# A change to a kernel

A Trainium2 kernel in raw Bass. Each change is traced through the code before it is run; then its result is given, and at the end why.

## The inputs

From the reference program:

~~~python
D_MODEL = 1024
BATCH = 1
SEQ = 1024
DEPTH = 2
DEC_BATCH = 8
DEC_SEQ = 1
PAST_LEN = 4096
PAGE_SIZE = 128
HEAD_DIM = 64
N_Q_HEADS = 8
N_KV_HEADS = 2
Q_PER_KV = N_Q_HEADS // N_KV_HEADS
ATTN_DIM = N_Q_HEADS * HEAD_DIM
KV_DIM = N_KV_HEADS * HEAD_DIM
CONV_GROUPS = 8
CONV_DIM = CONV_GROUPS * HEAD_DIM
MIX_DIM = ATTN_DIM + CONV_DIM
IN_DIM = ATTN_DIM + 2 * KV_DIM + 3 * CONV_DIM
WINDOW = 128
ATTN_BLOCK = 128
CONV_K = 3
ROPE_THETA = 10000.0
N_GROUPS = 4
EXPERTS_PER_GROUP = 8
N_EXPERTS = N_GROUPS * EXPERTS_PER_GROUP
TOP_K = 2
D_EXPERT = 512
MOE_BLOCK = 256
LN_EPS = 1e-5
DEEPNORM_ALPHA = (2 * DEPTH) ** 0.25
DEEPNORM_BETA = (8 * DEPTH) ** -0.25
kernel_name = 'hymba_swa_sinkconv_hmoe_step'
_drawn_inputs = setup_inputs
def setup_inputs(seed: int = 0) -> dict:
    key = jax.random.key(seed)
    ks = jax.random.split(key, 20)
    def nrm(k, shape, scale):
        return jax.random.normal(k, shape, jnp.float32) * scale
    buf = min(WINDOW, PAST_LEN)
    return {
        'x_prompt': nrm(ks[0], (BATCH, SEQ, D_MODEL), 1.0),
        'x_sample': nrm(ks[1], (DEC_BATCH, DEC_SEQ, D_MODEL), 1.0),
        'cache_k_win': nrm(ks[2], (DEPTH, DEC_BATCH, buf, N_KV_HEADS, HEAD_DIM), 1.0),
        'cache_v_win': nrm(ks[3], (DEPTH, DEC_BATCH, buf, N_KV_HEADS, HEAD_DIM), 1.0),
        'state_conv': nrm(ks[4], (DEPTH, DEC_BATCH, CONV_K - 1, CONV_DIM), 1.0),
        'w_in': nrm(ks[5], (DEPTH, D_MODEL, IN_DIM), D_MODEL ** -0.5),
        'w_o': nrm(ks[6], (DEPTH, MIX_DIM, D_MODEL), MIX_DIM ** -0.5 * DEEPNORM_BETA),
        'attn_sinks': nrm(ks[7], (DEPTH, N_Q_HEADS), 0.5),
        'conv_w': nrm(ks[8], (DEPTH, CONV_K, CONV_DIM), CONV_K ** -0.5),
        'ln1_g': 1.0 + nrm(ks[9], (DEPTH, D_MODEL), 0.02),
        'ln1_b': nrm(ks[10], (DEPTH, D_MODEL), 0.02),
        'w_router_group': nrm(ks[11], (DEPTH, D_MODEL, N_GROUPS), D_MODEL ** -0.5),
        'b_router_group': nrm(ks[12], (DEPTH, N_GROUPS), 0.01),
        'w_router_expert': nrm(ks[13], (DEPTH, D_MODEL, N_EXPERTS), D_MODEL ** -0.5),
        'b_router_expert': nrm(ks[14], (DEPTH, N_EXPERTS), 0.01),
        'w_gate': nrm(ks[15], (DEPTH, N_EXPERTS, D_MODEL, D_EXPERT), D_MODEL ** -0.5),
        'w_up': nrm(ks[16], (DEPTH, N_EXPERTS, D_MODEL, D_EXPERT), D_MODEL ** -0.5),
        'w_down': nrm(ks[17], (DEPTH, N_EXPERTS, D_EXPERT, D_MODEL), D_EXPERT ** -0.5 * DEEPNORM_BETA),
        'ln2_g': 1.0 + nrm(ks[18], (DEPTH, D_MODEL), 0.02),
        'ln2_b': nrm(ks[19], (DEPTH, D_MODEL), 0.02),
    }
def setup_inputs(seed=0):
    import zlib
    import numpy as np
    out = dict(_drawn_inputs(seed))
    spreads = {}
    factors = {'attn_sinks': 42.527, 'b_router_expert': 16.948, 'b_router_group': 8.0}
    for name, (base, spread) in spreads.items():
        noise = np.random.default_rng([zlib.crc32(name.encode()), seed]).standard_normal(out[name].shape)
        drawn = base * np.exp(spread * noise) if base else spread * noise
        out[name] = __import__('jax').numpy.asarray(drawn.astype(out[name].dtype))
    for name, factor in factors.items():
        out[name] = (out[name] * factor).astype(out[name].dtype)
    return out
~~~

## The kernel

This version passes the check below. Parts that the changes do not touch are left out, as marked.

~~~python
from contextlib import ExitStack, contextmanager
import numpy as np
import concourse.bass as bass
from concourse import mybir
F32 = mybir.dt.float32
I32 = mybir.dt.int32
ALU = mybir.AluOpType
ACT = mybir.ActivationFunctionType
AX = mybir.AxisListType
P = 128
DM = 1024
KD = DM // P
# ... lines 13 to 15 left out
T = SEQ + NS
NB = SEQ // P
NT = NB + 1
HD, NH, NKV = 64, 8, 2
QPK = NH // NKV
NG, NE_G = 4, 8
NE = NG * NE_G
DE = 512
FD = DE // P
NR = NG + NE
CG = 4
NTILE = 6 + 3 * CG
# ... lines 28 to 37 stand in the diff
BY_POOL = ("xg_in0", "xg_in1", "sc_out0", "sc_out1", "ov_x", "ov_sc")
SKIP = 1 << 20
PAST = 4096
def settle(eng, passed):
    eng.sem_inc(passed, 1)
class Steps:
    def __init__(self, eng, sem, passed=None):
        self.eng, self.sem, self.base, self.n, self.passed = eng, sem, 0, 0, passed
# ... lines 46 to 52 left out
    def link(self, ins):
        self.mark(ins)
        self.wait()
    @contextmanager
    def loop(self, count, per):
        base, n = self.base, self.n
        if self.passed is not None:
            settle(self.eng, self.passed)
        with self.eng.Fori(0, count) as i:
            self.base, self.n = base + n + i * per, 0
            yield i
            assert self.n == per, self.n
        self.base, self.n = base, n + count * per
def build(nc, a):
    ctx = ExitStack()
    with ctx:
        def sb(name, shape, dt=F32):
            return ctx.enter_context(nc.sbuf_tensor(name, shape, dt))
        def sem(name):
            return ctx.enter_context(nc.semaphore(name))
        def ds(i, n):
            return bass.ds(i, n)
        ident = sb("ident", [P, P])
# ... lines 76 to 78 left out
        iota = sb("iota", [P, P])
# ... lines 80 to 82 left out
        rank_desc = sb("rank_desc", [P, NE])
# ... lines 84 to 98 left out
        inv = sb("inv", [P, 3, NBLK])
        gidx = sb("gidx", [P, NBLK], I32)
        sidx = sb("sidx", [P, NBLK], I32)
        gcol = sb("gcol", [P, 2], I32)
        scol = sb("scol", [P, 2], I32)
        rki = sb("rki", [P, 2 * NT + NE], I32)
# ... lines 105 to 110 stand in the diff
        sm = sb("sm", [P, 2, 5, QPK])
        rl = sb("rl", [P, NH])
# ... lines 113 to 116 left out
        arena = sb("arena", [P, 39800])
        def at(off, *shape, parts=P):
            n = int(np.prod(shape))
            v = arena[0:parts, off:off + n]
            if len(shape) == 2:
                return v.rearrange("p (a b) -> p a b", a=shape[0])
            if len(shape) == 4:
                return v.rearrange("p (a b c d) -> p a b c d", a=shape[0], b=shape[1], c=shape[2])
            if len(shape) == 3:
                return v.rearrange("p (a b c) -> p a b c", a=shape[0], b=shape[1])
            return v
# ... lines 128 to 156 left out
        vS = at(38776, NS, P)
        rt = [at(33040 + 288 * n, NT, NE) for n in range(10)]
# ... lines 159 to 173 stand in the diff
        x2 = at(16448, 2, DM)
        def t2_of(t, rows):
            return t2[0:rows, ds(t, 1), :].rearrange("p a d -> p (a d)")
        ps = ctx.enter_context(nc.psum_tensor("ps", [P, 8, 512], F32))
        s = {n: sem(n) for n in (
# ... lines 179 to 181 left out
            "s_mm", "sm_ready", "p_ready", "pt_mm", "pt_ev", "pv_mm", "o_norm", "ot_mm", "ot_ev", "wo_in",
            "wo_mm", "xr_in0", "xr_in1", "ln_stat", "ln_rstd", "ln_hat", "ln_scaled", "ln_add", "x1_ready",
            "x1_out0", "x1_out1", "x1t_mm", "x1t_a", "x1t_d", "rt_mm", "lg_ev", "lnp_in", "smp_in",
# ... lines 185 to 191 stand in the diff
        N_CONST = 19
        block = ctx.enter_context(nc.Block())
        SIGNALS = {
            "sync": (
                "const_in", "copied", "ident_in", "l2_in0", "l2_in1", "lnp_in", "ov_w", "small_out", "smp_in", "state_in", "w_in0",
# ... lines 197 to 210 stand in the diff
            "gpsimd": (
# ... lines 212 to 214 left out
        def raise_to_base(eng, name):
            for n in SIGNALS[name]:
                eng.sem_inc(s[n], BASE)
        @block.sync
        def _(sp):
# ... lines 220 to 252 left out
            with sp.Fori(0, DEPTH) as l:
# ... lines 254 to 293 left out
                             ).then_inc(s["small_out"], 16)
# ... lines 295 to 309 stand in the diff
                sp.wait_ge(s["small_out"], BASE + 16 * 7 * (l + 1))
                settle(sp, s["sp_passed"])
# ... lines 312 to 318 stand in the diff
                sp.wait_ge(s["rt_mm"], BASE + NT * (l + 1))
                settle(sp, s["sp_passed"])
                sp.wait_ge(s["x1_out0"], BASE + 16 * 5 * (l + 1))
# ... lines 322 to 335 stand in the diff
                    sp.wait_ge(s["dn_mm"], BASE + NE * (l + 1) + 2)
                    settle(sp, s["sp_passed"])
                    with sp.Fori(0, OVER) as o:
                        sp.wait_ge(s["ov_dn"], BASE + OVER * l + o)
# ... lines 340 to 386 left out
        def _(pe):
            raise_to_base(pe, "tensor")
            mm = nc.tensor.matmul
            tr = nc.tensor.transpose
            pe.sem_inc(s["xt_mm"], 2)
            pe.sem_inc(s["proj_mm"], 6)
            pe.sem_inc(s["wo_mm"], 2)
            pe.sem_inc(s["gu_mm"], 4)
            pe.sem_inc(s["dn_mm"], 2)
# ... lines 396 to 414 left out
            with pe.Fori(0, DEPTH) as l:
# ... lines 416 to 547 left out
                for b in range(NS):
                    last = mm(ps[0:64, 0, 0:P + 1], qz[:, b * 64:(b + 1) * 64], kTs[:, b, :],
# ... lines 550 to 578 left out
                mm(ps[:, 5, 0:NE], ones[:], rt[6][:, 0, :], start=True, stop=True).then_inc(s["rk_c"], 1)
                for i in range(2 * NT):
                    if i % NT == 0:
                        pe.wait_ge(s["rk_r"], BASE + 2 * l + i // NT + 1)
# ... lines 583 to 637 stand in the diff
                    pe.wait_ge(s["y_d"], BASE + NE * (l + 1))
                    settle(pe, s["pe_passed"])
                    with pe.Fori(0, OVER) as o:
                        n = OVER * l + o
                        pe.wait_ge(s["ov_xin"], BASE + n + 1)
                        for k in range(KD):
                            last = tr(ps[:, k // 4, (k % 4) * P:(k % 4 + 1) * P], xg_by_row[0][:, k], ident[:])
                        last.then_inc(s["ov_xt"], 1)
                        pe.wait_ge(s["ov_xa"], BASE + n + 1)
                        pe.wait_ge(s["ov_w"], BASE + 48 * (n + 1))
                        for f in range(FD):
                            for w, bank in ((wg, 2), (wu, 4)):
                                for k in range(KD):
                                    last = mm(ps[:, bank, f * P:(f + 1) * P], w[0][:, k, f * P:(f + 1) * P],
                                              xgT[:, 0, k], start=(k == 0), stop=(k == KD - 1))
                        last.then_inc(s["ov_gu"], 1)
# ... lines 654 to 660 stand in the diff
                    pe.sem_inc(s["ov_xt"], OVER)
                    pe.sem_inc(s["ov_gu"], OVER)
                    pe.sem_inc(s["ov_dn"], OVER)
# ... lines 664 to 671 left out
        def _(act):
            raise_to_base(act, "scalar")
            act.sem_inc(s["xt_a"], 2)
            act.sem_inc(s["act_ev"], 6)
# ... lines 676 to 686 left out
            with act.Fori(0, DEPTH) as l:
# ... lines 688 to 719 left out
                def normed(b, rows):
                    m = NT * l + b
                    act.wait_ge(s["ln_rstd"], BASE + m + 1)
                    nc.scalar.activation(t1[0:rows], t1[0:rows], ACT.Identity, bias=rstd[0:rows, 0, 1:2],
                                         scale=rstd[0:rows, 0, 0:1]).then_inc(s["ln_hat"], 1)
# ... lines 725 to 758 left out
                x1t_evict(8, NS)
# ... lines 760 to 800 stand in the diff
                        act.wait_ge(s["ov_xt"], BASE + n + 1)
# ... lines 802 to 808 stand in the diff
                    act.sem_inc(s["ov_silu"], OVER)
                def normed2(t, slot, rows):
                    act.wait_ge(s["l2_rstd"], BASE + NT * l + t + 1)
                    nc.scalar.activation(t2_of(t, rows), t2_of(t, rows), ACT.Identity,
                                         bias=rstd[0:rows, slot, 1:2], scale=rstd[0:rows, slot, 0:1]
                                         ).then_inc(s["l2_hat"], 1)
# ... lines 815 to 825 left out
        def _(dve):
            raise_to_base(dve, "vector")
            v = nc.vector
            step = Steps(dve, s["dve_step"])
            dve.sem_inc(s["xt_d"], 2)
            dve.sem_inc(s["h_ready"], 4)
            v.memset(ones[:], 1.0).then_inc(s["init"], 1)
            v.memset(mhalf[:], -0.5).then_inc(s["init"], 1)
            v.memset(kwin[:], 0.0).then_inc(s["init"], 1)
            v.memset(vnat[:], 0.0).then_inc(s["init"], 1)
            v.memset(logits[:], 0.0).then_inc(s["init"], 1)
            v.memset(over_f[:], 0.0).then_inc(s["init"], 1)
# ... lines 838 to 856 left out
            with step.loop(DEPTH, STEPS_LAYER) as l:
                for r in range(5):
                    for ch in range(NCH):
                        i = NCH * r + ch
                        cols = slice(ch * CH, (ch + 1) * CH)
# ... lines 862 to 887 left out
                    v.tensor_tensor(gTg[:, SEQ:T], accs, bbuf[:, SEQ:T], ALU.mult).then_inc(s["conv_done"], 1)
# ... lines 889 to 1000 left out
                def op(ins):
                    step.link(ins)
                def tt(out, in0, in1, o):
                    step.link(v.tensor_tensor(out, in0, in1, o))
                def ts(out, in0, c1, c2, o1, o2=ALU.bypass):
                    step.link(v.tensor_scalar(out, in0, c1, c2, o1, o2))
# ... lines 1007 to 1010 left out
                L, E, tmp, M, before, total, g7, prod, r9 = rt[0], (rt[1], rt[2]), rt[3], rt[4], rt[5], rt[6], rt[7], rt[8], rt[9]
# ... lines 1012 to 1035 left out
                v.tensor_tensor(total[:, 0], before[:, NT - 1], M[:, NT - 1], ALU.add).then_inc(s["rk_m"], 1)
                dve.wait_ge(s["rk_exp"], BASE + l + 1)
                op(v.tensor_reduce(r9[:, :, 6], g7[:, :, 0:4], AX.X, ALU.add))
                ts(r9[:, :, 7], g7[:, :, 8], 1.0, None, ALU.add)
                tt(r9[:, :, 6], r9[:, :, 6], r9[:, :, 7], ALU.mult)
                gate = rk[:, 0]
# ... lines 1042 to 1052 stand in the diff
                   iota[0:1, 0:OVER].unsqueeze(2).broadcast_to([1, OVER, NE]), ALU.is_le)
                op(v.tensor_reduce(over_f[:, 0:OVER], over_cmp[:], AX.X, ALU.add))
                ts(over_f[:, 0:OVER], over_f[:, 0:OVER], float(NE - 1), None, ALU.min)
                op(v.tensor_copy(over_f[:, OVER:OVER + 1], ovs[0:1, 1, NE - 1:NE]))
                op(v.tensor_copy(over_f[:, OVER + 1:OVER + 2], over_f[:, OVER + 2:OVER + 3]))
# ... lines 1058 to 1081 stand in the diff
                    op(v.scalar_tensor_tensor(col[:, c], valid[:], -1.0, col[:, c], ALU.add, ALU.add))
                for k in range(2):
# ... lines 1084 to 1089 left out
                    for q, w in ((2, gate), (1, kscale), (0, tokens1)):
                        ins = v.tensor_tensor(block_of[:, c, q * NBLK:(q + 1) * NBLK], in_block,
# ... lines 1092 to 1095 left out
                dve.wait_ge(s["rk_inv"], BASE + l + 1)
                op(v.tensor_copy(inv[:].rearrange("p q n -> p (q n)"), ps[:, 0, 0:3 * NBLK]))
                skip, row = prod[:, 0:2, :].rearrange("p a b -> p (a b)")[:, 0:NBLK], tmp[:, 0:2, :].rearrange("p a b -> p (a b)")[:, 0:NBLK]
                ts(skip, inv[:, 0], 0.0, float(SKIP), ALU.is_equal, ALU.mult)
                op(v.scalar_tensor_tensor(row, inv[:, 0], -1.0, skip, ALU.add, ALU.add))
# ... lines 1101 to 1149 stand in the diff
                with dve.Else():
                    dve.sem_inc(s["ov_h"], OVER)
                    dve.sem_inc(s["ov_y"], OVER)
                def add2(t, slot, rows, turn):
                    m = NT * l + t
                    dve.wait_ge(s[f"l2_in{slot}"], BASE + 48 * ((5 - slot) * l + turn + 1))
# ... lines 1156 to 1158 left out
                    v.tensor_tensor(tv, tv, l2in[0:rows, slot, DM:2 * DM], ALU.add).then_inc(s["l2_add"], 1)
# ... lines 1160 to 1182 left out
        def _(pool):
# ... lines 1184 to 1194 left out
            with step.loop(DEPTH, STEPS_POOL) as l:
                for r in range(5):
                    for ch in range(NCH):
                        cols = slice(ch * CH, (ch + 1) * CH)
# ... lines 1199 to 1237 left out
                pool.sem_inc(s["smp_q"], 1)
# ... lines 1239 to 1245 left out
                inverse1(6, P)
# ... lines 1247 to 1290 stand in the diff
                    for slot in range(2):
# ... lines 1292 to 1294 left out
                    with pool.Fori(0, OVER) as o:
                        n = OVER * l + o
                        sent = 16 * (OVER * before + o + 1)
                        pool.wait_ge(s["ov_xt"], BASE + n)
# ... lines 1299 to 1303 left out
                        g.indirect_dma_start(out=xg[:, 0], out_offset=None, in_=a["xs1"],
                                             in_offset=bass.IndirectOffsetOnAxis(ap=gcol[:, 0:1], axis=0),
# ... lines 1306 to 1310 left out
                        g.indirect_dma_start(out=a["ytok"].rearrange("k t d -> (k t) d"),
                                             out_offset=bass.IndirectOffsetOnAxis(ap=scol[:, 0:1], axis=0),
# ... lines 1313 to 1339 left out
def kernel(**inputs):
# ... lines 1341 to 1344 left out
    L = DEPTH
    f32 = _np.float32
    A, KV, C = NH * HD, NKV * HD, CG * P
    cols = [_np.arange(A, A + KV)]
# ... lines 1349 to 1351 left out
    at_b, at_c, at_h = A + 2 * KV, A + 2 * KV + C, A + 2 * KV + 2 * C
# ... lines 1353 to 1401 left out
    for name, v in arrays.items():
        feed[f"in_{name}"] = v = _np.ascontiguousarray(v)
        aps[name] = nc.dram_tensor(f"in_{name}", v.shape, mybir.dt.from_np(v.dtype), kind="ExternalInput").ap()
    for name, shape in outs.items():
        aps[name] = nc.dram_tensor(f"out_{name}", shape, F32, kind="ExternalOutput").ap()
    aps["xs1"] = nc.dram_tensor("xs1", (T, DM), F32).ap()
    aps["ytok"] = nc.dram_tensor("ytok", (2, T, DM), F32).ap()
# ... lines 1409 to 1421 left out
~~~

## The check

Each version is built for the chip and then run in the instruction-level simulator with its race detector on. The run must end, and the outputs must be finite and agree with the reference within bounds. A version can fail by a data race, a semaphore race, a deadlock, NaN or inf, wrong values, a read of memory that it has not written, or a refusal by the build. The simulator fills memory that was never written with NaN and refuses most reads of bytes that still belong to an earlier tile.

## Change 1, to the kernel above

~~~diff
--- before.py
+++ after.py
@@ -28,10 +28,14 @@
 CH = T // 3
 NCH = 3
 OVER = (2 * T) // P
+FIRST = 2
+WIDE = 18
+NPAIR = NE - WIDE
+HALF = P // 2
 NBLK = NE + OVER
 ALPHA = (2 * DEPTH) ** 0.25
 EPS = 1e-5
-STEPS_LAYER = 275
+STEPS_LAYER = 292
 STEPS_POOL = 147
 BIG = 1e30
 BASE = 2
@@ -105,6 +109,7 @@
         over_cmp = sb("over_cmp", [1, OVER, NE])
         over_f = sb("over_f", [1, OVER + 3])
         over = sb("over", [1, OVER + 3], I32)
+        order = sb("order", [1, NE], I32)
         stat = sb("stat", [P, 12])
         mv = sb("mv", [P, 2, 2])
         rstd = sb("rstd", [P, 2, 2])
@@ -159,15 +164,17 @@
         slot_of = at(26704, 2 * NT, P)
         block_of = at(29552, 2 * NT, 3 * NBLK)
         rk = at(36464, 12, 2 * NT)
-        ovs = at(36680, 4, NE)
+        ovs = at(36680, 8, NE)
+        versus = at(37744, NE, NE)
         wg = (at(8256, KD, DE), at(0, KD, DE))
         wu = (at(12352, KD, DE), at(4096, KD, DE))
         wd = (at(16448, FD, DM), at(20544, FD, DM))
         xg = at(24656, 2, DM)
         xg_by_row = [xg[:, n].rearrange("t (p k) -> t k p", k=KD) for n in range(2)]
         xgT = at(26704, 2, KD, P)
-        sg = at(28752, FD, P)
-        hT = at(29264, 2, FD, P)
+        sg = at(28752, FD * P)
+        hid = at(29264, FD * P)
+        hT = at(29776, FD, P)
         ys = at(30288, 2, DM)
         l2in = at(8256, 2, 3 * DM)
         t2 = at(21648, NT, DM)
@@ -185,7 +192,7 @@
             "smp_q", "smp_s", "smp_max", "smp_p", "smp_n", "smp_t", "smp_pt", "smp_o", "smp_sel", "smp_ot", "smp_mix",
             "small_out", "rk_m", "rk_c", "rk_r", "rk_inv", "idx_ready",
             "wg_in0", "wg_in1", "wu_in0", "wu_in1", "wd_in0", "wd_in1", "xg_in0", "xg_in1", "xg_mm",
-            "xg_a", "xg_d", "gu_mm", "silu", "h_ready", "dn_mm", "y_a", "y_d", "sc_out0", "sc_out1",
+            "xg_a", "xg_d", "gu_mm", "silu", "h_ready", "dn_mm", "y_a", "y_d", "sc_out0", "sc_out1", "ht_mm", "ht_a", "ht_d",
             "l2_in0", "l2_in1", "l2_add", "l2_stat", "l2_rstd", "l2_hat", "l2_scaled", "dve_step", "pool_step",
             "pe_passed", "dve_passed", "pool_passed", "sp_passed", "rk_exp", "rk_soft",
             "ys_free", "ov_xin", "ov_out", "ov_w", "ov_x", "ov_col", "ov_xt", "ov_xa", "ov_gu", "ov_silu", "ov_h", "ov_dn", "ov_y", "ov_sc")}
@@ -197,14 +204,14 @@
                 "w_in1", "w_in2", "wd_in0", "wd_in1", "wg_in0", "wg_in1", "wo_in", "wu_in0", "wu_in1", "x1_out0",
                 "x1_out1", "x2_out0", "x2_out1", "xin0", "xin1", "xr_in0", "xr_in1"),
             "tensor": (
-                "dn_mm", "gu_mm", "ot_mm", "ov_dn", "ov_gu", "ov_xt", "proj_mm", "pt_mm", "pv_mm", "rk_c", "rk_inv",
+                "dn_mm", "gu_mm", "ht_mm", "ot_mm", "ov_dn", "ov_gu", "ov_xt", "proj_mm", "pt_mm", "pv_mm", "rk_c", "rk_inv",
                 "rot_mm", "rt_mm", "s_mm", "smp_o", "smp_ot", "smp_s", "smp_t", "v_t", "wo_mm", "x1t_mm", "xg_mm",
                 "xt_mm"),
             "scalar": (
-                "act_ev", "l2_hat", "ln_hat", "ot_ev", "ov_silu", "ov_xa", "p_ready", "pt_ev", "rk_exp", "silu",
+                "act_ev", "ht_a", "l2_hat", "ln_hat", "ot_ev", "ov_silu", "ov_xa", "p_ready", "pt_ev", "rk_exp", "silu",
                 "smp_n", "x1t_a", "xg_a", "xt_a", "y_a"),
             "vector": (
-                "conv_done", "h_ready", "idx_ready", "init", "l2_add", "l2_scaled", "l2_stat", "lg_ev", "ln_add",
+                "conv_done", "h_ready", "ht_d", "idx_ready", "init", "l2_add", "l2_scaled", "l2_stat", "lg_ev", "ln_add",
                 "ln_scaled", "ln_stat", "o_norm", "ov_h", "ov_y", "rk_m", "rk_r", "rk_soft", "rope_done",
                 "rot_used", "sm_ready", "smp_max", "smp_mix", "smp_p", "smp_pt", "smp_sel", "v_ev", "x1_ready", "x1t_d", "xg_d",
                 "xt_d", "y_d"),
@@ -295,15 +302,15 @@
                 sp.dma_start(a["o_vs"][l, :, P - 1, :], vnew).then_inc(s["small_out"], 16)
                 sp.dma_start(a["o_cp"][l], upo[:]).then_inc(s["small_out"], 16)
                 sp.dma_start(a["o_cs"][l], su[:]).then_inc(s["small_out"], 16)
-                def gate_up_in(e, slot):
-                    sp.wait_ge(s["gu_mm"], BASE + 2 * (NE * l + e) + 2)
+                def gate_up_in(n, slot, e):
+                    sp.wait_ge(s["gu_mm"], BASE + 2 * (NE * l + n) + 2)
                     settle(sp, s["sp_passed"])
                     sp.dma_start(wg[slot], a["w_gate"][l, e].rearrange("(p k) f -> p k f", p=P)
                                  ).then_inc(s[f"wg_in{slot}"], 16)
                     sp.dma_start(wu[slot], a["w_up"][l, e].rearrange("(p k) f -> p k f", p=P)
                                  ).then_inc(s[f"wu_in{slot}"], 16)
-                def down_in(e, slot):
-                    sp.wait_ge(s["dn_mm"], BASE + NE * l + e + 1)
+                def down_in(n, slot, e):
+                    sp.wait_ge(s["dn_mm"], BASE + NE * l + n + 1)
                     settle(sp, s["sp_passed"])
                     sp.dma_start(wd[slot], a["w_down"][l, e].rearrange("(k p) f -> p k f", p=P)
                                  ).then_inc(s[f"wd_in{slot}"], 16)
@@ -312,7 +319,7 @@
                 sp.wait_ge(s["gate_staged"], BASE + NT * (l + 1))
                 settle(sp, s["sp_passed"])
                 res_in(8, 0, NS, NT * l + 7)
-                gate_up_in(0, 0)
+                gate_up_in(0, 0, 0)
                 x1_out(6, 0, P)
                 x1_out(7, 1, P)
                 x1_out(8, 0, NS)
@@ -322,14 +329,20 @@
                 settle(sp, s["sp_passed"])
                 sp.wait_ge(s["x1_out1"], BASE + 16 * 4 * (l + 1))
                 settle(sp, s["sp_passed"])
-                down_in(0, 0)
-                gate_up_in(1, 1)
-                down_in(1, 1)
-                settle(sp, s["sp_passed"])
-                with sp.Fori(0, NE // 2 - 1) as i:
-                    for slot in range(2):
-                        gate_up_in(2 * i + slot + 2, slot)
-                        down_in(2 * i + slot + 2, slot)
+                down_in(0, 0, 0)
+                gate_up_in(1, 1, 1)
+                down_in(1, 1, 1)
+                def ranked_in(n, slot, col):
+                    e = sp.value_load(order[0:1, ds(col, 1)], min_val=0, max_val=NE - 1)
+                    gate_up_in(n, slot, e)
+                    down_in(n, slot, e)
+                sp.wait_ge(s["idx_ready"], BASE + l + 1)
+                settle(sp, s["sp_passed"])
+                with sp.Fori(0, NPAIR) as i:
+                    ranked_in(2 * i + 2, 0, i + FIRST)
+                    ranked_in(2 * i + 3, 1, i + WIDE)
+                for slot in range(2):
+                    ranked_in(NE - 2 + slot, slot, WIDE - 2 + slot)
                 sp.wait_ge(s["idx_ready"], BASE + l + 1)
                 settle(sp, s["sp_passed"])
                 with sp.If(sp.value_load(over[0:1, OVER:OVER + 1], min_val=0, max_val=OVER) > 0):
@@ -583,55 +596,81 @@
                     last = mm(ps[:, 0, 0:3 * NBLK], slot_of[:, i], block_of[:, i],
                               start=(i == 0), stop=(i == 2 * NT - 1))
                 last.then_inc(s["rk_inv"], 1)
-                def gathered(e, slot, turn):
+                def gathered(e, slot, turn, rows):
                     n = NE * l + e
                     pe.wait_ge(s[f"xg_in{slot}"], 16 * (NE // 2 * l + turn + 1))
                     pe.wait_ge(s["xg_a"], BASE + n)
                     pe.wait_ge(s["xg_d"], BASE + n)
                     for k in range(KD):
-                        last = tr(ps[:, k // 4, (k % 4) * P:(k % 4 + 1) * P], xg_by_row[slot][:, k], ident[:])
+                        last = tr(ps[:, k // 4, (k % 4) * P:(k % 4) * P + rows], xg_by_row[slot][0:rows, k],
+                                  ident[0:rows, 0:rows])
                     last.then_inc(s["xg_mm"], 1)
-                def gate_up(e, slot, turn):
+                def gate_up(e, slot, turn, rows):
                     n = NE * l + e
                     pe.wait_ge(s["xg_a"], BASE + n + 1)
                     pe.wait_ge(s["xg_d"], BASE + n + 1)
                     pe.wait_ge(s[f"wg_in{slot}"], BASE + 16 * (NE // 2 * l + turn + 1))
                     pe.wait_ge(s[f"wu_in{slot}"], BASE + 16 * (NE // 2 * l + turn + 1))
-                    pe.wait_ge(s["h_ready"], BASE + 2 * n + 2)
-                    for f in range(FD):
-                        bank, c = 2 + 2 * slot + f // 2, (f % 2) * P
-                        for w, at_c in ((wg, c), (wu, c + 2 * P)):
+                    pe.wait_ge(s["h_ready"], BASE + 2 * n)
+                    for q in range(2):
+                        cols = slice(q * 256, (q + 1) * 256)
+                        if rows == P:
+                            for w, at_c in ((wg, 0), (wu, 256)):
+                                for k in range(KD):
+                                    last = mm(ps[:, 2 + q, at_c:at_c + 256], xgT[:, slot, k], w[slot][:, k, cols],
+                                              start=(k == 0), stop=(k == KD - 1))
+                        else:
                             for k in range(KD):
-                                last = mm(ps[:, bank, at_c:at_c + P], w[slot][:, k, f * P:(f + 1) * P],
-                                          xgT[:, slot, k], start=(k == 0), stop=(k == KD - 1))
-                        if f % 2:
-                            last.then_inc(s["gu_mm"], 1)
-                def down(e, slot, turn):
+                                mm(ps[HALF:P, 2 + q, 0:256], xgT[:, slot, k, 0:HALF], wg[slot][:, k, cols],
+                                   start=(k == 0), stop=(k == KD - 1))
+                                last = mm(ps[0:HALF, 2 + q, 0:256], xgT[:, slot, k, 0:HALF], wu[slot][:, k, cols],
+                                          start=(k == 0), stop=(k == KD - 1))
+                        last.then_inc(s["gu_mm"], 1)
+                def hidden_turned(e, rows):
                     n = NE * l + e
-                    pe.wait_ge(s["h_ready"], BASE + 2 * n + 2 + 4)
+                    pe.wait_ge(s["ht_a"], BASE + n)
+                    pe.wait_ge(s["ht_d"], BASE + n)
+                    for q in range(2):
+                        pe.wait_ge(s["h_ready"], BASE + 2 * n + q + 1)
+                        for f in range(2 * q, 2 * q + 2):
+                            last = tr(ps[:, 4 + q, (f % 2) * P:(f % 2) * P + rows], hid[0:rows, f * P:(f + 1) * P],
+                                      ident[0:rows, 0:rows])
+                        last.then_inc(s["ht_mm"], 1)
+                def down(e, slot, turn, rows):
+                    n = NE * l + e
+                    pe.wait_ge(s["ht_a"], BASE + n + 1)
+                    pe.wait_ge(s["ht_d"], BASE + n + 1)
                     pe.wait_ge(s[f"wd_in{slot}"], BASE + 16 * (NE // 2 * l + turn + 1))
                     pe.wait_ge(s["y_a"], BASE + n)
                     pe.wait_ge(s["y_d"], BASE + n)
-                    for h in range(2):
+                    if rows == P:
+                        for h in range(2):
+                            for f in range(FD):
+                                last = mm(ps[:, 6 + h, :], hT[:, f], wd[slot][:, f, h * 512:(h + 1) * 512],
+                                          start=(f == 0), stop=(f == FD - 1))
+                    else:
                         for f in range(FD):
-                            last = mm(ps[:, 6 + h, :], hT[:, slot, f], wd[slot][:, f, h * 512:(h + 1) * 512],
+                            mm(ps[0:HALF, 6, :], hT[:, f, 0:HALF], wd[slot][:, f, 0:512],
+                               start=(f == 0), stop=(f == FD - 1))
+                            last = mm(ps[HALF:P, 7, :], hT[:, f, 0:HALF], wd[slot][:, f, 512:DM],
                                       start=(f == 0), stop=(f == FD - 1))
                     last.then_inc(s["dn_mm"], 1)
-                gathered(0, 0, 0)
+                def pair(e, turn, second, then):
+                    gate_up(e, 0, turn, P)
+                    gathered(e + 1, 1, turn, second)
+                    hidden_turned(e, P)
+                    down(e, 0, turn, P)
+                    gate_up(e + 1, 1, turn, second)
+                    if then:
+                        gathered(e + 2, 0, turn + 1, P)
+                    hidden_turned(e + 1, second)
+                    down(e + 1, 1, turn, second)
+                gathered(0, 0, 0, P)
+                pair(0, 0, P, True)
                 settle(pe, s["pe_passed"])
-                with pe.Fori(0, NE // 2 - 1) as i:
-                    gate_up(2 * i, 0, i)
-                    gathered(2 * i + 1, 1, i)
-                    down(2 * i, 0, i)
-                    gate_up(2 * i + 1, 1, i)
-                    gathered(2 * i + 2, 0, i + 1)
-                    down(2 * i + 1, 1, i)
-                i = NE // 2 - 1
-                gate_up(2 * i, 0, i)
-                gathered(2 * i + 1, 1, i)
-                down(2 * i, 0, i)
-                gate_up(2 * i + 1, 1, i)
-                down(2 * i + 1, 1, i)
+                with pe.Fori(0, NPAIR) as i:
+                    pair(2 * i + 2, i + 1, HALF, True)
+                pair(NE - 2, NE // 2 - 1, P, False)
                 settle(pe, s["pe_passed"])
                 with pe.If(pe.value_load(over[0:1, OVER:OVER + 1], min_val=0, max_val=OVER) > 0):
                     pe.wait_ge(s["y_a"], BASE + NE * (l + 1))
@@ -654,7 +693,7 @@
                         pe.wait_ge(s["ov_h"], BASE + n + 1)
                         for h in range(2):
                             for f in range(FD):
-                                last = mm(ps[:, 6 + h, :], hT[:, 0, f], wd[0][:, f, h * 512:(h + 1) * 512],
+                                last = mm(ps[:, 6 + h, :], hT[:, f], wd[0][:, f, h * 512:(h + 1) * 512],
                                           start=(f == 0), stop=(f == FD - 1))
                         last.then_inc(s["ov_dn"], 1)
                 with pe.Else():
@@ -760,41 +799,44 @@
                 act.wait_ge(s["rk_soft"], BASE + l + 1)
                 nc.scalar.activation(rt[7][:, :, 0:NG], rt[7][:, :, 0:NG], ACT.Exp)
                 nc.scalar.activation(rt[7][:, :, 8:9], rt[7][:, :, 8:9], ACT.Exp).then_inc(s["rk_exp"], 1)
-                def xg_evict(e, slot):
+                def xg_evict(e, slot, rows):
                     n = NE * l + e
                     act.wait_ge(s["xg_mm"], BASE + n + 3)
                     act.wait_ge(s["gu_mm"], BASE + 2 * n + 2)
-                    nc.scalar.copy(xgT[:, slot, 0:4].rearrange("p k t -> p (k t)"), ps[:, 0, :]
+                    nc.scalar.copy(xgT[:, slot, 0:4, 0:rows], ps[:, 0, :].rearrange("p (k t) -> p k t", k=4)[:, :, 0:rows]
                                    ).then_inc(s["xg_a"], 1)
-                def silu(e, slot):
+                def silu(e, rows):
                     n = NE * l + e
                     for q in range(2):
                         act.wait_ge(s["gu_mm"], BASE + 2 * n + q + 1 + 4)
-                        act.wait_ge(s["h_ready"], BASE + 2 * n + q - 1 + 4)
-                        nc.scalar.activation(sg[:, 2 * q:2 * q + 2].rearrange("p f t -> p (f t)"),
-                                             ps[:, 2 + 2 * slot + q, 0:2 * P], ACT.Silu
-                                             ).then_inc(s["silu"], 1)
-                def y_evict(e, slot, turn, col):
+                        act.wait_ge(s["h_ready"], BASE + 2 * n + q - 1)
+                        src = ps[:, 2 + q, 0:256] if rows == P else ps[HALF:P, 2 + q, 0:256]
+                        nc.scalar.activation(sg[0:rows, q * 256:(q + 1) * 256], src, ACT.Silu).then_inc(s["silu"], 1)
+                def ht_evict(e, rows):
+                    n = NE * l + e
+                    act.wait_ge(s["ht_mm"], BASE + 2 * n + 1)
+                    nc.scalar.copy(hT[:, 0:2, 0:rows], ps[:, 4, 0:256].rearrange("p (f t) -> p f t", f=2)[:, :, 0:rows]
+                                   ).then_inc(s["ht_a"], 1)
+                def y_evict(e, slot, rows):
                     n = NE * l + e
                     act.wait_ge(s["dn_mm"], BASE + n + 3)
                     act.wait_ge(s["ys_free"], BASE + n + 1)
-                    nc.scalar.activation(ys[:, slot, 0:512], ps[:, 6, :], ACT.Copy, scale=col).then_inc(s["y_a"], 1)
-                def gate_of(e):
-                    return inv[:, 2, ds(e, 1)]
-                xg_evict(0, 0)
-                with act.Fori(0, NE // 2 - 1) as i:
-                    silu(2 * i, 0)
-                    xg_evict(2 * i + 1, 1)
-                    y_evict(2 * i, 0, i, gate_of(2 * i))
-                    silu(2 * i + 1, 1)
-                    xg_evict(2 * i + 2, 0)
-                    y_evict(2 * i + 1, 1, i, gate_of(2 * i + 1))
-                i = NE // 2 - 1
-                silu(2 * i, 0)
-                xg_evict(2 * i + 1, 1)
-                y_evict(2 * i, 0, i, gate_of(2 * i))
-                silu(2 * i + 1, 1)
-                y_evict(2 * i + 1, 1, i, gate_of(2 * i + 1))
+                    nc.scalar.copy(ys[0:rows, slot, 0:512], ps[0:rows, 6, :]).then_inc(s["y_a"], 1)
+                def pair(e, second, then):
+                    silu(e, P)
+                    xg_evict(e + 1, 1, second)
+                    ht_evict(e, P)
+                    y_evict(e, 0, P)
+                    silu(e + 1, second)
+                    if then:
+                        xg_evict(e + 2, 0, P)
+                    ht_evict(e + 1, second)
+                    y_evict(e + 1, 1, second)
+                xg_evict(0, 0, P)
+                pair(0, P, True)
+                with act.Fori(0, NPAIR) as i:
+                    pair(2 * i + 2, HALF, True)
+                pair(NE - 2, P, False)
                 with act.If(act.value_load(over[0:1, OVER:OVER + 1], min_val=0, max_val=OVER) > 0):
                     with act.Fori(0, OVER) as o:
                         n = OVER * l + o
@@ -802,7 +844,7 @@
                         nc.scalar.copy(xgT[:, 0].rearrange("p k t -> p (k t)"),
                                        ps[:, 0:2, :].rearrange("p a b -> p (a b)")).then_inc(s["ov_xa"], 1)
                         act.wait_ge(s["ov_gu"], BASE + n + 1)
-                        nc.scalar.activation(sg.rearrange("p f t -> p (f t)"), ps[:, 2, :], ACT.Silu
+                        nc.scalar.activation(sg, ps[:, 2, :], ACT.Silu
                                              ).then_inc(s["ov_silu"], 1)
                 with act.Else():
                     act.sem_inc(s["ov_xa"], OVER)
@@ -1042,11 +1084,23 @@
                 op(v.reciprocal(gate[:, 0:NT], r9[:, :, 6]))
                 tt(gate[:, NT:2 * NT], gate[:, 0:NT], g7[:, :, 8], ALU.mult)
                 dve.wait_ge(s["rk_c"], BASE + l + 1)
-                ts(ovs[:, 0], ps[:, 5, 0:NE], 127.0, None, ALU.add)
+                key, place, wide_of, spare = ovs[:, 3], ovs[:, 4], ovs[:, 5], ovs[:, 6]
+                op(v.scalar_tensor_tensor(key, ps[:, 5, 0:NE], float(NE), rank_desc[:], ALU.mult, ALU.add))
+                ts(key[:, 0:FIRST], key[:, 0:FIRST], 1e6, None, ALU.add)
+                tt(versus, key.unsqueeze(1).broadcast_to([P, NE, NE]), key.unsqueeze(2).broadcast_to([P, NE, NE]), ALU.is_gt)
+                op(v.tensor_reduce(place, versus, AX.X, ALU.add))
+                one = versus[0:1]
+                tt(one, place[0:1].unsqueeze(1).broadcast_to([1, NE, NE]),
+                   iota[0:1, 0:NE].unsqueeze(2).broadcast_to([1, NE, NE]), ALU.is_equal)
+                tt(one, one, iota[0:1, 0:NE].unsqueeze(1).broadcast_to([1, NE, NE]), ALU.mult)
+                op(v.tensor_reduce(spare[0:1], one, AX.X, ALU.add))
+                op(v.tensor_copy(order[:], spare[0:1]))
+                ts(wide_of, place, WIDE - 0.5, float(HALF), ALU.is_lt, ALU.mult)
+                tt(ovs[:, 0], ps[:, 5, 0:NE], wide_of, ALU.subtract)
+                ts(ovs[:, 0], ovs[:, 0], 127.0 - HALF, 0.0, ALU.add, ALU.max)
                 op(v.tensor_copy(rki[:, 0:NE], ovs[:, 0]))
                 ts(rki[:, 0:NE], rki[:, 0:NE], 7, None, ALU.logical_shift_right)
                 op(v.tensor_copy(ovs[:, 0], rki[:, 0:NE]))
-                ts(ovs[:, 0], ovs[:, 0], -1.0, 0.0, ALU.add, ALU.max)
                 op(v.tensor_tensor_scan(ovs[:, 1], ones[:, 0:NE], ovs[:, 0], 0.0, ALU.mult, ALU.add))
                 tt(ovs[:, 2], ovs[:, 1], ovs[:, 0], ALU.subtract)
                 tt(over_cmp[:], ovs[0:1, 1:2, :].broadcast_to([1, OVER, NE]),
@@ -1058,24 +1112,31 @@
                 op(v.tensor_copy(over[:], over_f[:]))
                 op(v.scalar_tensor_tensor(over_f[:, OVER + 2:OVER + 3], over_f[:, OVER:OVER + 1], 1.0,
                                           over_f[:, OVER + 2:OVER + 3], ALU.min, ALU.add))
-                rank, expert, base, hi, lo, col, low = (rk[:, n] for n in range(1, 8))
+                rank, home, base, hi, lo, col, low = (rk[:, n] for n in range(1, 8))
                 for k in range(2):
                     c = slice(k * NT, (k + 1) * NT)
                     tt(prod, ps[:, 4, 0:NT * NE].rearrange("p (t e) -> p t e", t=NT), E[k], ALU.mult)
                     op(v.tensor_reduce(rank[:, c], prod, AX.X, ALU.add))
                     tt(prod, ovs[:, 2:3, :].broadcast_to([P, NT, NE]), E[k], ALU.mult)
                     op(v.tensor_reduce(base[:, c], prod, AX.X, ALU.add))
-                    ts(expert[:, c], r9[:, :, 3 + 2 * k], -1.0, float(NE), ALU.mult, ALU.add)
+                    tt(prod, ovs[:, 4:5, :].broadcast_to([P, NT, NE]), E[k], ALU.mult)
+                    op(v.tensor_reduce(home[:, c], prod, AX.X, ALU.add))
+                ts(col, home, WIDE - 0.5, float(HALF), ALU.is_lt, ALU.mult)
+                ts(col, col, float(HALF), None, ALU.add)
+                tt(lo, rank, col, ALU.subtract)
+                ts(low, lo, 0.0, None, ALU.is_ge)
+                ts(lo, lo, 0.0, None, ALU.max)
                 ri = rki[:, 0:2 * NT]
-                op(v.tensor_copy(ri, rank))
+                op(v.tensor_copy(ri, lo))
                 ts(ri, ri, 7, None, ALU.logical_shift_right)
                 op(v.tensor_copy(hi, ri))
-                op(v.scalar_tensor_tensor(lo, hi, -128.0, rank, ALU.mult, ALU.add))
-                ts(low, hi, 1.0, None, ALU.min)
+                op(v.scalar_tensor_tensor(col, hi, float(P), col, ALU.mult, ALU.add))
+                tt(col, col, low, ALU.mult)
+                tt(lo, rank, col, ALU.subtract)
                 tt(base, base, hi, ALU.add)
-                tt(base, base, expert, ALU.subtract)
-                op(v.scalar_tensor_tensor(base, base, float(NE - 1), low, ALU.add, ALU.mult))
-                tt(col, base, expert, ALU.add)
+                tt(base, base, home, ALU.subtract)
+                op(v.scalar_tensor_tensor(base, base, float(NE), low, ALU.add, ALU.mult))
+                tt(col, base, home, ALU.add)
                 for k in range(2):
                     c = slice(k * NT, (k + 1) * NT)
                     tt(col[:, c], col[:, c], valid[:], ALU.mult)
@@ -1101,49 +1162,54 @@
                 op(v.tensor_copy(gidx[:], row))
                 op(v.scalar_tensor_tensor(row, inv[:, 1], float(T), row, ALU.mult, ALU.add))
                 v.tensor_copy(sidx[:], row).then_inc(s["idx_ready"], 1)
-                def xg_evict(e, slot):
+                def xg_evict(e, slot, rows):
                     n = NE * l + e
                     dve.wait_ge(s["xg_mm"], BASE + n + 3)
                     dve.wait_ge(s["gu_mm"], BASE + 2 * n + 2)
-                    v.tensor_copy(xgT[:, slot, 4:8].rearrange("p k t -> p (k t)"), ps[:, 1, :]).then_inc(s["xg_d"], 1)
-                def hidden(e, slot):
+                    v.tensor_copy(xgT[:, slot, 4:8, 0:rows], ps[:, 1, :].rearrange("p (k t) -> p k t", k=4)[:, :, 0:rows]
+                                  ).then_inc(s["xg_d"], 1)
+                def hidden(e, col, rows):
                     n = NE * l + e
-                    dve.wait_ge(s["dn_mm"], BASE + n + 1)
                     for q in range(2):
                         dve.wait_ge(s["silu"], BASE + 2 * n + q + 1)
-                        v.tensor_tensor(hT[:, slot, 2 * q:2 * q + 2].rearrange("p f t -> p (f t)"),
-                                        ps[:, 2 + 2 * slot + q, 2 * P:4 * P],
-                                        sg[:, 2 * q:2 * q + 2].rearrange("p f t -> p (f t)"), ALU.mult
-                                        ).then_inc(s["h_ready"], 1)
-                def y_evict(e, slot, turn):
+                        dve.wait_ge(s["ht_mm"], BASE + 2 * n + q - 1)
+                        up = ps[:, 2 + q, 256:512] if rows == P else ps[0:HALF, 2 + q, 0:256]
+                        cols = slice(q * 256, (q + 1) * 256)
+                        v.scalar_tensor_tensor(hid[0:rows, cols], up, inv[0:rows, 2, ds(col, 1)], sg[0:rows, cols],
+                                               ALU.mult, ALU.mult).then_inc(s["h_ready"], 1)
+                def ht_evict(e, rows):
+                    n = NE * l + e
+                    dve.wait_ge(s["ht_mm"], BASE + 2 * n + 2)
+                    v.tensor_copy(hT[:, 2:4, 0:rows], ps[:, 5, 0:256].rearrange("p (f t) -> p f t", f=2)[:, :, 0:rows]
+                                  ).then_inc(s["ht_d"], 1)
+                def y_evict(e, slot, rows):
                     n = NE * l + e
                     dve.wait_ge(s["dn_mm"], BASE + n + 3)
                     dve.wait_ge(s["ys_free"], BASE + n + 1)
-                    v.tensor_scalar(ys[:, slot, 512:DM], ps[:, 7, :], inv[:, 2, ds(e, 1)], None, ALU.mult
-                                    ).then_inc(s["y_d"], 1)
-                xg_evict(0, 0)
+                    v.tensor_copy(ys[0:rows, slot, 512:DM], ps[P - rows:P, 7, :]).then_inc(s["y_d"], 1)
+                def pair(e, cols, second, then):
+                    hidden(e, cols[0], P)
+                    xg_evict(e + 1, 1, second)
+                    ht_evict(e, P)
+                    y_evict(e, 0, P)
+                    hidden(e + 1, cols[1], second)
+                    if then:
+                        xg_evict(e + 2, 0, P)
+                    ht_evict(e + 1, second)
+                    y_evict(e + 1, 1, second)
+                xg_evict(0, 0, P)
+                pair(0, (0, 1), P, True)
                 settle(dve, s["dve_passed"])
-                with dve.Fori(0, NE // 2 - 1) as i:
-                    hidden(2 * i, 0)
-                    xg_evict(2 * i + 1, 1)
-                    y_evict(2 * i, 0, i)
-                    hidden(2 * i + 1, 1)
-                    xg_evict(2 * i + 2, 0)
-                    y_evict(2 * i + 1, 1, i)
-                i = NE // 2 - 1
-                hidden(2 * i, 0)
-                xg_evict(2 * i + 1, 1)
-                y_evict(2 * i, 0, i)
-                hidden(2 * i + 1, 1)
-                y_evict(2 * i + 1, 1, i)
+                with dve.Fori(0, NPAIR) as i:
+                    pair(2 * i + 2, (i + FIRST, i + WIDE), HALF, True)
+                pair(NE - 2, (WIDE - 2, WIDE - 1), P, False)
                 settle(dve, s["dve_passed"])
                 with dve.If(dve.value_load(over[0:1, OVER:OVER + 1], min_val=0, max_val=OVER) > 0):
                     settle(dve, s["dve_passed"])
                     with dve.Fori(0, OVER) as o:
                         n = OVER * l + o
                         dve.wait_ge(s["ov_silu"], BASE + n + 1)
-                        v.tensor_tensor(hT[:, 0].rearrange("p f t -> p (f t)"), ps[:, 4, :],
-                                        sg.rearrange("p f t -> p (f t)"), ALU.mult).then_inc(s["ov_h"], 1)
+                        v.tensor_tensor(hT.rearrange("p f t -> p (f t)"), ps[:, 4, :], sg, ALU.mult).then_inc(s["ov_h"], 1)
                         dve.wait_ge(s["ov_dn"], BASE + n + 1)
                         v.tensor_scalar(ys[:, 0], ps[:, 6:8, :].rearrange("p a b -> p (a b)"),
                                         inv[:, 2, ds(o + NE, 1)], None, ALU.mult).then_inc(s["ov_y"], 1)
@@ -1247,44 +1313,50 @@
                 stage_gate(8, 0, NS)
                 inverse1(7, P)
                 inverse1(8, NS)
-                def gather(e, slot, turn):
+                def gather(e, slot, col, rows):
                     n = NE * l + e
                     pool.wait_ge(s["xg_mm"], BASE + n + 1)
                     settle(pool, s["pool_passed"])
-                    step.link(g.tensor_copy(gcol[:, slot:slot + 1], gidx[:, ds(e, 1)]))
-                    g.indirect_dma_start(out=xg[:, slot], out_offset=None, in_=a["xs1"],
-                                         in_offset=bass.IndirectOffsetOnAxis(ap=gcol[:, slot:slot + 1], axis=0),
+                    step.link(g.tensor_copy(gcol[:, slot:slot + 1], gidx[:, ds(col, 1)]))
+                    g.indirect_dma_start(out=xg[0:rows, slot], out_offset=None, in_=a["xs1"],
+                                         in_offset=bass.IndirectOffsetOnAxis(ap=gcol[0:rows, slot:slot + 1], axis=0),
                                          bounds_check=T - 1, oob_is_err=False).then_inc(s[f"xg_in{slot}"], 16)
-                def scatter(e, slot, turn):
+                def scatter(e, slot, turn, col, rows):
                     n = NE * l + e
                     if turn is not None:
                         pool.wait_ge(s[f"sc_out{slot}"], 16 * (NE // 2 * l + turn))
                         settle(pool, s["pool_passed"])
-                    step.link(g.tensor_copy(scol[:, slot:slot + 1], sidx[:, ds(e, 1)]))
+                    step.link(g.tensor_copy(scol[:, slot:slot + 1], sidx[:, ds(col, 1)]))
                     pool.sem_inc(s["ys_free"], 1)
                     pool.wait_ge(s["y_a"], BASE + n + 1)
                     pool.wait_ge(s["y_d"], BASE + n + 1)
                     settle(pool, s["pool_passed"])
                     g.indirect_dma_start(out=a["ytok"].rearrange("k t d -> (k t) d"),
-                                         out_offset=bass.IndirectOffsetOnAxis(ap=scol[:, slot:slot + 1], axis=0),
-                                         in_=ys[:, slot], in_offset=None,
+                                         out_offset=bass.IndirectOffsetOnAxis(ap=scol[0:rows, slot:slot + 1], axis=0),
+                                         in_=ys[0:rows, slot], in_offset=None,
                                          bounds_check=2 * T - 1, oob_is_err=False).then_inc(s[f"sc_out{slot}"], 16)
                 pool.wait_ge(s["idx_ready"], BASE + l + 1)
                 pool.wait_ge(s["x1_out0"], BASE + 16 * 5 * (l + 1))
                 pool.wait_ge(s["x1_out1"], BASE + 16 * 4 * (l + 1))
                 pool.wait_ge(s["smp_mix"], BASE + l + 1)
                 pool.wait_ge(s["wo_mm"], BASE + NT * (l + 1) + 2)
-                gather(0, 0, 0)
-                gather(1, 1, 0)
+                gather(0, 0, 0, P)
+                gather(1, 1, 1, P)
+                scatter(0, 0, None, 0, P)
+                gather(2, 0, FIRST, P)
+                scatter(1, 1, None, 1, P)
+                gather(3, 1, WIDE, HALF)
+                with step.loop(NPAIR - 1, 4) as i:
+                    scatter(2 * i + 2, 0, i + 1, i + FIRST, P)
+                    gather(2 * i + 4, 0, i + FIRST + 1, P)
+                    scatter(2 * i + 3, 1, i + 1, i + WIDE, HALF)
+                    gather(2 * i + 5, 1, i + WIDE + 1, HALF)
+                scatter(NE - 4, 0, NE // 2 - 2, WIDE - 3, P)
+                gather(NE - 2, 0, WIDE - 2, P)
+                scatter(NE - 3, 1, NE // 2 - 2, NE - 1, HALF)
+                gather(NE - 1, 1, WIDE - 1, P)
                 for slot in range(2):
-                    scatter(slot, slot, None)
-                    gather(slot + 2, slot, 1)
-                with step.loop(NE // 2 - 2, 4) as i:
-                    for slot in range(2):
-                        scatter(2 * i + slot + 2, slot, i + 1)
-                        gather(2 * i + slot + 4, slot, i + 2)
-                for slot in range(2):
-                    scatter(NE - 2 + slot, slot, NE // 2 - 1)
+                    scatter(NE - 2 + slot, slot, NE // 2 - 1, WIDE - 2 + slot, P)
                 settle(pool, s["pool_passed"])
                 with pool.If(pool.value_load(over[0:1, OVER:OVER + 1], min_val=0, max_val=OVER) > 0):
                     pool.wait_ge(s["xg_mm"], BASE + NE * (l + 1) + 2)
~~~

### Trace

1. The diff in order.
- Constants: FIRST 2, WIDE 18, NPAIR 14, HALF 64, STEPS_LAYER 275 to 292.
- New SBUF `order`; `ovs` grows to 8 rows; `versus`, `hid` are new; `sg` and `hT` are reshaped, `hT` single.
- New semaphores `ht_mm`, `ht_a`, `ht_d`, each in a SIGNALS list.
- Sync: weight loads take position n and expert e, ranked through `order`.
- Tensor: tokens become stationary, gate and up in banks 2 and 3, hidden transposed into banks 4 and 5, down in 6 and 7, half-width variants.
- Scalar: `silu`, `ht_evict`, plain-copy `y_evict`; overflow path follows.
- Vector: ranking, capacities, column arithmetic, `hidden` with the gate folded in, `ht_evict`, pairs.
- Pool: gather and scatter by column, 128 or 64 rows.

2. Arena. With T = 1032, OVER is 16 and NBLK 48. `ovs` covers 36680 to 36936. `versus` covers 37744 to 38768, below `vS` at 38776. `sg` ends at 29264, `hid` at 29776, `hT` at 30288, where `ys` begins. These abut without overlap. Other tenants of 36808 to 36936 and of the `versus` range stand in omitted lines.

3. Step count. The ranking adds ten linked operations and drops the old max, +9. The k loop replaces one `ts` by two operations, twice, +2. Five operations follow for capacities, +5. The old pair (`lo`, `low`) becomes three, +1. The sum is 17, and 275 + 17 = 292. The loop assertion holds.

4. Capacity arithmetic. For a wide expert `ovs[:,0]` is count - 64 + 63 = count - 1, shifted by 7: 128 gives 0, 129 gives 1. For a narrow one it is count + 63: 64 gives 0, 65 gives 1. For a token of rank 64 in a narrow expert, `col` = 64, `lo` = 0, `low` = 1, `hi` = 0, position 0, block 32 + base. For rank 63, `low` = 0 and it stays in its home column at row 63. This agrees.

5. Positions. Sync visits `order` columns 2..15 with slot 0 and 18..31 with slot 1, then 16 and 17. Pool gathers column 2 and 18, then in 13 trips 3..15 and 19..31, then 16 and 17. Vector uses (i + 2, i + 18), then (16, 17). Engines agree. `order` is written before `idx_ready`, which sync awaits before the first `value_load`.

6. Does place 0 always hold expert 0? `ts(key[:, 0:FIRST], key[:, 0:FIRST], 1e6, None, ALU.add)` adds the same amount to both keys, while each already contains 32 times its count. `place` counts the larger keys. If expert 1 has more tokens than expert 0, place(1) = 0 and place(0) = 1. Yet `gate_up_in(0, 0, 0)` and `gate_up_in(1, 1, 1)` load experts 0 and 1 at fixed positions. Columns 0 and 1 would then meet each other's weights. This depends on the drawn counts in two layers; it yields wrong values when they fall that way.

7. Half tiles. `ps[HALF:P, 2 + q, 0:256]` and `ps[0:HALF, ...]` interleave accumulation groups in one bank but in different quadrants (64..127 and 0..63). The Trainium skill's PSUM page puts the flag clearing at bank × written quadrants, so neither clears the other. `sg[0:64]` is read with PSUM 0..63, while silu reads PSUM 64..127 and writes SBUF 0..63. The down halves use banks 6 and 7 apart, and `ps[P - rows:P, 7, :]` takes 64..127, where the group wrote. These are consistent.

8. `h_ready` levels. Vector starts with `raise_to_base`, +2, and then the printed line `dve.sem_inc(s["h_ready"], 4)`. No hunk touches that line. So the level before any hidden work is BASE + 4 = 6. `hidden` adds 2 per position: after position n it stands at BASE + 4 + 2(n + 1). The old `down` waited for `BASE + 2 * n + 2 + 4`, which included the 4.

9. The new waits. `hidden_turned` has `pe.wait_ge(s["h_ready"], BASE + 2 * n + q + 1)`. For n = 0, q = 0 it asks for 3, and q = 1 asks for 4; the level is already 6. For n = 10, it asks for 23 and 24; after only position 9's predecessor, that is after positions 0..8, the level is 2 + 4 + 18 = 24. For n = 31 it asks for 65 and 66, and after position 29 the level is 66. So the wait always lags two positions and never covers the `hid` data being transposed.

10. Is another edge covering it? Before `hidden_turned(0, P)` the tensor engine runs `gate_up(0)`, then `gathered(1)`. The latter waits for `xg_a` and `xg_d` at BASE + 1, raised by `xg_evict(0)`, which vector runs before `hidden(0)`. The `ht_a` and `ht_d` waits ask for BASE + 0. None follows `hidden(0)`. `dve` writes `hid[0:rows, cols]` only after `silu`, itself after `gu_mm`. Nothing orders this write before the transpose that reads `hid[0:rows, f * P:(f + 1) * P]`.

11. Does the overwrite of banks 2 and 3 stand too? `gate_up(1)` waits `h_ready` at BASE + 2, already met, but also `xg_d` at BASE + 2, raised by `xg_evict(1)`, which follows `hidden(0)` on vector; a Vector instruction that is complete at that point is implied by the in-order queue. In `pair`, `gate_up(e)` at the next pair likewise needs `xg_evict(e + 2)`, after `hidden(e + 1)`. That side is closed by the eviction semaphores. In `silu`, the early `h_ready` wait has `gu_mm` of the same position, which itself follows those evictions for q = 0; this closes reuse of `sg` across positions.

12. Does the read meet unwritten bytes instead? `hid` lies at 29264 to 29776, inside `slot_of` (26704 to 29008 ends below) and `block_of` (29552 to 32144). Columns 29264 to 29552 belong to earlier arena tenants in omitted lines. The access is in any case an unordered read beside a vector write of the same SBUF bytes. `ht_evict` waits on `ht_mm`, raised by those early transposes, so `hT` would carry stale data onward.

13. Other chains. `ht_mm` for `hidden`: q = 0 waits BASE + 2n - 1, needing the first transposes of position n - 1 to be complete before columns 0..255 of `hid` are rewritten; q = 1 waits BASE + 2n. `xg_mm` and `dn_mm` keep their +2 starts, and their waits use `+ 3` and `+ 1` as before. No cycle appears, since the faulty wait is only too weak.

14. Weighing. The weak `h_ready` wait exists on every schedule and for any data, from position 0 of layer 0, before outputs can be compared. The tie of experts 0 and 1 to fixed places depends on counts and shows later, as wrong values. The expected first failure is the race detector reporting the tensor engine's read of `hid` against vector's write.

Verdict before the run: it fails with a data race (chance of passing: 4 in 100).

### Result

The version failed with a data race.

~~~text
RaceCondition: Single-core race (core 0)
READ(arena) without proper synchronization with prior op WRITE(arena) which is DVE instruction #400, but this READ is only synchronized with DVE instructions through #399.
Prior Instruction I-5246 : DVE TensorScalarPtr wait:S[ht_mm]>=R[DVE_tmp_5243] out=[dt.float32@arena_set+29264:[[39800, 128], [1, 256]]] in=[dt.float32@ps_set+1280:[[4096, 128], [1, 256]], dt.float32@inv_set+96:[[144, 128], [1, 1]], dt.float32@arena_set+28752:[[39800, 128], [1, 256]]] op0=AluOpType.mult reverse0=False op1=AluOpType.mult reverse1=False apply_transpose=False is_tensor_scalar_addr=False is_scalar_tensor_tensor=True is_tensor_tensor_scan=False negate_second_output=False  update:S[h_ready]++1
Current Instruction I-2377 :  PE Matmult wait:S[h_ready]>=R[PE_tmp_2374] out=[dt.float32@ps_set+2048:[[4096, 128], [1, 128]]] in=[dt.float32@ident_set:[[128, 128], [1, 128]], dt.float32@arena_set+29264:[[39800, 128], [1, 128]]] start_tensor_calc=True stop_tensor_calc=True is_transpose=True tile_size=(128, 128) tile_position=(0, 0) 
~~~

## Trying a fix

Steps 8 to 10 found it: the kept `dve.sem_inc(s["h_ready"], 4)` lets PE Matmult I-2377 read `arena` at 29264 (`hid`) before DVE I-5246, instruction #400, writes it. All three new `h_ready` waits assume no head start, so dropping it mends each. Step 6's tie is mended as well.

~~~diff
--- before.py
+++ after.py
@@ -871,5 +871,4 @@
             step = Steps(dve, s["dve_step"])
             dve.sem_inc(s["xt_d"], 2)
-            dve.sem_inc(s["h_ready"], 4)
             v.memset(ones[:], 1.0).then_inc(s["init"], 1)
             v.memset(mhalf[:], -0.5).then_inc(s["init"], 1)
@@ -1087,5 +1086,5 @@
                 key, place, wide_of, spare = ovs[:, 3], ovs[:, 4], ovs[:, 5], ovs[:, 6]
                 op(v.scalar_tensor_tensor(key, ps[:, 5, 0:NE], float(NE), rank_desc[:], ALU.mult, ALU.add))
-                ts(key[:, 0:FIRST], key[:, 0:FIRST], 1e6, None, ALU.add)
+                op(v.scalar_tensor_tensor(key[:, 0:FIRST], rank_desc[:, 0:FIRST], 1e5, key[:, 0:FIRST], ALU.mult, ALU.add))
                 tt(versus, key.unsqueeze(1).broadcast_to([P, NE, NE]), key.unsqueeze(2).broadcast_to([P, NE, NE]), ALU.is_gt)
                 op(v.tensor_reduce(place, versus, AX.X, ALU.add))
~~~

After position n, `h_ready` stands at BASE + 2(n + 1), exactly what `hidden_turned` asks; `gate_up` and `silu` then cover the previous position, and no cycle appears. The key line stays one linked operation, so 292 holds, and its 1e5 gap exceeds 32 times 1032 tokens. It relies on `rank_desc` likely being NE minus the expert. Arena tenants and left-out waits could still hide a second fault; a pass is more likely than not. Chance of passing: 77 in 100.

The patched version passed the check.

The run confirms the cure on the simulator's schedule and its values; no chip run of the patched version was made. It gives up only a starting credit, with no order beyond what the three waits were written for and no part of the change. The key line, not tried alone, stays unproven and guesses at the left-out filling of `rank_desc`. "exactly what `hidden_turned` asks" holds for q = 1; q = 0 asks one less.

## Why change 1 failed

The rule that decides the case is a count: a wait for at least a value covers a write only if the starting credits plus the earlier increments stay below that value. It comes from the code's own levels and the message. Before the change the old `down` included the credit of 4 in its wait, which protected its read of `hT`.

A chip would be harmed: its engines are ordered only by semaphores, by the Trainium skill's overview, so the transpose can read old `hid` bytes.

The trace in hindsight. The forecast was right. Steps 8 to 10 decided it.

Step 12 is false in "inside `slot_of`": `slot_of` ends at 29008, and `hid` starts at 29264; of the two, only `block_of`, from 29552, overlaps it. Step 12 also placed the tenants of 29264 to 29552 in omitted lines alone, but the printed `t2` (21648 to 30864) covers all of `hid`. Step 13's "`xg_mm` and `dn_mm` keep their +2 starts" rests on left-out lines for `xg_mm`.

Step 6's second fault follows from the printed key, though no run shows it. The patched version weights `rank_desc[:, 0:FIRST]` by 1e5, which outweighs the counts if neighbouring values differ by one. That `rank_desc` puts expert 0 first is likely; its filling is left out.

To carry over. When a change gives an existing semaphore new waits, add up its starting credits, the `sem_inc` lines outside the diff included, and check that no wait which must see a write, with nothing else ordering the two, can be met before that write's own increment. A wait that only guards the reuse of a buffer may rightly be met at the start, as `gate_up` is for position 0 of layer 0.
